# A change to a kernel

A Trainium2 kernel in raw Bass. Each change is traced through the code before it is run; then its result is given, and at the end why.

## The inputs

From the reference program:

~~~python
D_MODEL = 1024
BATCH = 1
SEQ = 512
DEPTH = 1
N_META = 16
ATTN_HEADS = 4
ATTN_HEAD_DIM = 64
ATTN_VALUE_DIM = 2 * ATTN_HEAD_DIM
ATTN_WIDTH = ATTN_HEADS * ATTN_VALUE_DIM
CONV_WIDTH = D_MODEL - ATTN_WIDTH
CONV_K = 3
MIX_WIDTH = ATTN_WIDTH + CONV_WIDTH
IN_PROJ_WIDTH = 3 * ATTN_WIDTH + 3 * CONV_WIDTH
N_EXPERTS = 16
EC_CAPACITY_FACTOR = 2
D_FF_EXPERT = 2 * D_MODEL
ROPE_THETA = 10000.0
Q_BLOCK = 128
NORM_EPS = 1e-6
DEPTH_2 = 2
CHUNK = 64
N_MEM = 256
N_A_LAYERS = DEPTH_2 // 2
N_B_LAYERS = DEPTH_2 - N_A_LAYERS
EPS = 1e-6
M_HEADS = 4
M_HEAD_DIM = D_MODEL // M_HEADS
M_WIDTH = M_HEADS * M_HEAD_DIM
CONV_W = 4
B_HEADS = 8
QK_NOPE = 128
QK_ROPE = 64
QK_HEAD = QK_NOPE + QK_ROPE
V_HEAD = 128
B_WIDTH = B_HEADS * V_HEAD
Q_LORA = 384
KV_LORA = 256
MEM_HEADS = 4
MEM_HEAD_DIM = 128
MEM_WIDTH = MEM_HEADS * MEM_HEAD_DIM
A_IN = 2 * M_WIDTH + 3 * M_WIDTH + 2 * M_HEADS + 2 * MEM_WIDTH
B_IN = Q_LORA + B_WIDTH + 2 * MEM_WIDTH
A_MIX = M_WIDTH + MEM_WIDTH
def setup_inputs(seed=0):
    out = dict(first_inputs(seed))
    for name, value in second_inputs(seed + 1).items():
        if name != "x":
            out[name + "_2"] = value
    return out
def setup_inputs(seed=0):
    import zlib
    import numpy as np
    out = dict(_drawn_inputs(seed))
    spreads = {}
    factors = {'lambda_q1': 8.0,
     'attn_subln_g': 4.578,
     'ffn_norm_g': 4.658,
     'a_norm_2': 6.581,
     'a_conv_b_2': 64.0,
     'a_ig_bias_2': 200.0,
     'a_h_norm_2': 8.0,
     'b_norm_2': 8.0,
     'b_q_lat_norm_2': 8.0,
     'b_q_gain_2': 8.0,
     'kv_norm_2': 8.0,
     'kv_lat_norm_2': 8.0,
     'k_gain_2': 8.0,
     'mem_norm_2': 8.0,
     'mem_q_gain_2': 8.0,
     'mem_k_gain_2': 8.0}
    for name, (base, spread) in spreads.items():
        noise = np.random.default_rng([zlib.crc32(name.encode()), seed]).standard_normal(out[name].shape)
        drawn = base * np.exp(spread * noise) if base else spread * noise
        out[name] = __import__('jax').numpy.asarray(drawn.astype(out[name].dtype))
    for name, factor in factors.items():
        out[name] = (out[name] * factor).astype(out[name].dtype)
    return out
~~~

## The kernel

This version passes the check below. Parts that the changes do not touch are left out, as marked.

~~~python
from contextlib import ExitStack
import numpy as np
# ... lines 3 to 8 stand in the diff
AX = mybir.AxisListType
P = 128
D = 1024
KD = D // P
META = 16
SEQ = 512
L1 = META + SEQ
TILES1 = [(i * P, min(P, L1 - i * P)) for i in range(-(-L1 // P))]
TILES2 = [(i * P, P) for i in range(SEQ // P)]
HALF1 = L1 // 2
EPS = 1e-6
LAM_INIT = 0.2
AH, AV = 4, 128
NE = 16
CAP = 2 * L1 // NE
FF = 2 * D
FH = FF // 2
ROUNDS = -(-CAP // 8)
MEM = 256
MH, MDH = 4, 256
MW = MH * MDH
MEMH, MEMD = 4, 128
BH = 8
NOPE, ROPE = 128, 64
QKH = NOPE + ROPE
QL, KVL = 384, 256
# ... lines 35 to 40 stand in the diff
PI_C = float(np.float32(TWO_PI - PI_A - PI_B))
ROUND = 12582912.0
# ... lines 43 to 53 left out
    after = (i[:, None] > i[None, :])
# ... lines 55 to 63 left out
class Steps:
    def __init__(self, sem):
        self.sem, self.count = sem, 0
    def on(self, engine):
        def step(ins):
            self.count += 1
            ins.then_inc(self.sem, 1)
            engine.wait_ge(self.sem, self.count)
        return step
class Machine:
    def __init__(self, nc, ctx, dram):
        self.nc, self.ctx, self.dram = nc, ctx, dram
        self.stage, self.stage_sems, self.cooling = 0, [], []
        self.ps = ctx.enter_context(nc.psum_tensor("ps", [P, 8, 512], F32))
        self.ring_at = 16640
        self.keep_at = self.ring_at + NSLOT * SLOT * 4
# ... lines 80 to 85 stand in the diff
        self.upto = self.masks[:, 2 * P:3 * P]
        self.after = self.masks[:, 3 * P:4 * P]
# ... lines 88 to 94 left out
        self.gpe = self.keep("gpe", [P, 2, ROPE])
        self.gate_bias = self.keep("gate_bias", [P, 2 * MH])
        self.arena = self.keep_end
        self.dve_steps = Steps(self.lasting("dve_step"))
        self.act_steps = Steps(self.lasting("act_step"))
        self.pool_steps = Steps(self.lasting("pool_step"))
        self.block_loaded = [self.lasting("block_loaded0"), self.lasting("block_loaded1")]
        self.block_free = {}
        self.sent = 0
# ... lines 104 to 110 stand in the diff
        s = self.nc.alloc_semaphore(name)
        self.stage_sems.append(s)
        return s
# ... lines 114 to 120 left out
    def at(self, name, shape, offset, dt=F32):
        return self.nc.alloc_sbuf_tensor_at(name, shape, dt, offset=offset)
    def keep(self, name, shape, dt=F32):
        t = self.at(name, shape, self.keep_end, dt)
        size = 4 * int(np.prod(shape[1:]))
        self.keep_end += -(-size // 32) * 32
        return t
    def area(self, name, shape, offset, dt=F32):
        assert self.arena + offset + 4 * int(np.prod(shape[1:])) <= 229344, name
        return self.at(name, shape, self.arena + offset, dt)
    def low(self, name, shape, offset):
        assert offset + 4 * int(np.prod(shape[1:])) <= 6 * SLOT * 4
        return self.at(name, shape, self.low_ring + offset)
    def col(self, name, k=0):
        n = self.col_of[name] + k
        return self.cols[:, n // P, n % P:n % P + 1]
    def colrange(self, name, k):
        n = self.col_of[name]
        assert n // P == (n + k - 1) // P, name
        return self.cols[:, n // P, n % P:n % P + k]
    def block_view(self, n):
        _, k, cols = self.blocks[n]
        flat = self.ring[:, 3 * (n % 2):3 * (n % 2) + 3, :].rearrange("p a b -> p (a b)")
        return flat[:, 0:k * cols].rearrange("p (k c) -> p k c", k=k)
    def send_blocks(self, sp, upto):
        while self.sent < min(upto, len(self.blocks)):
            n = self.sent
            src, k, cols = self.blocks[n]
            if n >= 2 and self.block_free[n - 2][0] == self.stage:
                sp.wait_ge(*self.block_free[n - 2][1:])
# ... lines 151 to 157 stand in the diff
            i = j if j < 8 else j - 12
            w = w_up if i % 2 else w_gate
            src = w[0, e, 2 * P * (i // 2):2 * P * (i // 2 + 1), half * FH:(half + 1) * FH]
        else:
            half = 0 if j < 12 else 1
            i = j - 8 if j < 12 else j - 20
            src = w_down[0, e, half * FH + 2 * P * i:half * FH + 2 * P * (i + 1), :]
        if len(src.shape) == 3:
# ... lines 166 to 177 stand in the diff
def wait_counted(engine, sem, value, passed):
    engine.wait_ge(sem, value)
    engine.sem_inc(passed, 1)
def spread(ap, n):
    p, k = ap.shape
    return ap.unsqueeze(2).to_broadcast([p, k, n])
def norm_stage(m, name, x, tiles, outs, temp, tail=None):
    nc, ps = m.nc, m.ps
# ... lines 186 to 188 left out
    ss = m.at(f"{name}_ss", [P, 3, nt], temp + 12 * D)
# ... lines 190 to 196 left out
    with nc.Block() as block:
# ... lines 198 to 202 left out
        def _(dve):
# ... lines 204 to 212 left out
            nc.vector.reciprocal(ss[:, 2, :], ss[:, 1, :]).then_inc(inverse_ready, 1)
            u = 0
            for t, (t0, n) in enumerate(tiles):
                for half in range(2):
                    dve.wait_ge(turned, u + 1)
                    bank = ps[:, u % 8, :].rearrange("p (k c) -> p k c", k=4)[:, :, 0:n]
# ... lines 219 to 224 left out
        def _(act):
            act.wait_ge(squared, nt)
            nc.scalar.activation(ss[:, 1, :], ss[:, 0, :], ACT.Sqrt, bias=m.eps[:, 0:1]).then_inc(root_ready, 1)
# ... lines 228 to 249 left out
class Gemm:
    def __init__(self, m, name, jobs, pairs=4):
# ... lines 252 to 255 left out
        self.units = []
        count = {"act": 0, "dve": 0}
# ... lines 258 to 267 left out
        j, u, _, _ = self.units[n]
        job = self.jobs[j]
        pair = 2 * (n % self.pairs)
        ps = self.m.ps
# ... lines 272 to 279 left out
    def products(self, pe, after=None):
        m = self.m
        for n, (j, u, _, _) in enumerate(self.units):
            job = self.jobs[j]
            w = m.block_view(self.first + j)
            k_tiles, cols = m.blocks[self.first + j][1:]
            if u == 0:
                m.wait_block(pe, self.first + j)
                if "needs" in job:
                    pe.wait_ge(*job["needs"])
            if n >= self.pairs:
                _, _, engine, count = self.units[n - self.pairs]
                pe.wait_ge(self.out[engine], count)
            act = job["act"]
            out = self.psum(n)
            if job["kind"] == "features":
                tokens = act.shape[2]
                halves = [(0, tokens)] if tokens <= 512 else [(0, tokens // 2), (tokens // 2, tokens)]
                for h, (a, b) in enumerate(halves):
                    to = out if len(halves) == 1 else out[:, h, :]
                    for k in range(k_tiles):
                        ins = pe.matmul(to, w[:, k, u * P:(u + 1) * P], act[:, k, a:b],
                                        start=(k == 0), stop=(k == k_tiles - 1))
            else:
                t0, rows = job["tiles"][u]
                for k in range(k_tiles):
                    ins = pe.matmul(out, act[:, k, t0:t0 + rows], w[:, k, :],
                                    start=(k == 0), stop=(k == k_tiles - 1))
            ins.then_inc(self.ready, 1)
            if after:
                after(pe, n)
    def take(self, which, engine, step):
        for n, (j, u, name, count) in enumerate(self.units):
# ... lines 313 to 320 left out
    def send(self, sp, ahead=2):
        self.m.send_blocks(sp, self.first + len(self.jobs) + ahead)
def setup_stage(m, h, turns, rows, names):
    nc, ps, dram = m.nc, m.ps, m.dram
# ... lines 325 to 329 left out
    cleared = m.sem("rows_cleared")
# ... lines 331 to 335 left out
    at, m.col_of, loads = 0, {}, []
    for name, src in names:
# ... lines 338 to 395 left out
    nc, ps = m.nc, m.ps
# ... lines 397 to 444 left out
def diff_attention_stage(m, qk, v, raw, mixed, at):
    nc, ps = m.nc, m.ps
    units = [(h, t) for h in range(AH) for t in range(len(TILES1))]
    e = m.area("da_e", [P, 2, 2, L1], at)
    pt = m.area("da_pt", [P, 2, len(TILES1), P], at + 16 * L1)
# ... lines 450 to 461 stand in the diff
    pt_ready = m.sem("da_pt_ready")
    summed = m.sem("da_summed")
# ... lines 464 to 468 left out
    cleared = m.sem("da_cleared")
    mixed_taken = m.sem("da_mixed_taken")
    nt = len(TILES1)
    with nc.Block() as block:
        @block.tensor
        def _(pe):
# ... lines 475 to 487 stand in the diff
                n = TILES1[t][1]
                pe.wait_ge(mixed_ready, u + 1)
# ... lines 490 to 515 left out
        def _(dve):
            step = m.dve_steps.on(dve)
            nc.vector.memset(ss[:], 1.0).then_inc(cleared, 1)
            dve.wait_ge(cleared, 1)
            step(nc.vector.tensor_scalar(m.col("subln"), m.col("subln"), 1.0 - LAM_INIT, None, ALU.mult))
            def combine(u):
# ... lines 522 to 527 left out
                nc.vector.scalar_tensor_tensor(out=e[0:n, b, 0, :], in0=e[0:n, b, 0, :], scalar=st[0:n, b, 4:5],
                                               in1=e[0:n, b, 1, :], op0=ALU.mult,
                                               op1=ALU.add).then_inc(mixed_ready, 1)
            def squares(u):
# ... lines 532 to 534 left out
                nc.vector.tensor_tensor_reduce(
                    out=junk[0:n, :], in0=o[0:n, t, h, :], in1=o[0:n, t, h, :], scale=1.0 / AV, scalar=0.0,
                    op0=ALU.mult, op1=ALU.add,
                    accum_out=ss[0:n, 0, t * AH + h:t * AH + h + 1]).then_inc(squared, 1)
                dve.wait_ge(squared, u + 1)
            for u, (h, t) in enumerate(units):
                n = TILES1[t][1]
                for i in range(2):
                    dve.wait_ge(scored, 2 * u + i + 1)
# ... lines 544 to 555 left out
            for t, (t0, n) in enumerate(TILES1):
                dve.wait_ge(o_turned, t + 1)
                bank = ps[:, t % 4, :].rearrange("p (k c) -> p k c", k=4)[:, :, 0:n]
                nc.vector.tensor_scalar(mixed[:, 0:AH, t0:t0 + n], bank, m.col("subln"), None,
                                        ALU.mult).then_inc(mixed_taken, 1)
        def after_unit(act, u):
# ... lines 562 to 567 left out
            nc.scalar.activation(pt[0:w, u % 2, 4, 0:n], ps[0:w, 5, 0:n], ACT.Copy).then_inc(pt_ready, 1)
            act.wait_ge(summed, u + 1)
            nc.scalar.activation(o[0:n, t, h, :], ps[0:n, 6 + u % 2, 0:AV], ACT.Copy).then_inc(o_ready, 1)
        @block.scalar
        def _(act):
# ... lines 573 to 586 left out
            nc.scalar.activation(ss[:, 1, :], ss[:, 0, :], ACT.Sqrt, bias=m.eps[:, 0:1]).then_inc(root, 1)
        @block.gpsimd
# ... lines 589 to 603 stand in the diff
        def f(step, u, psum):
            n = tiles[u][1]
            to = x[0:n, u, c * 512:(c + 1) * 512]
            return nc.vector.tensor_tensor(to, psum, to, ALU.add)
# ... lines 608 to 622 left out
def router_stage(m, hn, at):
    nc, ps = m.nc, m.ps
# ... lines 625 to 633 left out
    scored = m.sem("router_scored")
# ... lines 635 to 639 left out
    picks_turned = m.sem("router_picks_turned")
    with nc.Block() as block:
# ... lines 642 to 648 stand in the diff
            for t, (t0, n) in enumerate(TILES1):
                for k in range(KD):
                    ins = pe.matmul(ps[0:n, t, 0:NE], hn[:, k, t0:t0 + n], w[:, k, :],
                                    start=(k == 0), stop=(k == KD - 1))
                ins.then_inc(scored, 1)
# ... lines 654 to 660 left out
            pe.transpose(ps[0:CAP, 0, NE:2 * NE], idxf[:, 0:CAP], m.ident[0:NE, 0:NE]).then_inc(picks_turned, 1)
        @block.vector
        def _(dve):
            step = m.dve_steps.on(dve)
            step(nc.vector.memset(aff[:], 0.0))
            for t, (_, n) in enumerate(TILES1):
                dve.wait_ge(scored, t + 1)
                step(nc.vector.tensor_copy(aff[0:n, t, :], ps[0:n, t, 0:NE]))
            step(nc.vector.tensor_reduce(st[:, 0, 0:nt], aff[:], AX.X, ALU.max))
            nc.vector.tensor_tensor(aff[:], aff[:], spread(st[:, 0, 0:nt], NE), ALU.subtract).then_inc(shifted, 1)
# ... lines 671 to 673 left out
            nc.vector.tensor_tensor(aff[:], aff[:], spread(st[:, 2, 0:nt], NE), ALU.mult).then_inc(normed, 1)
# ... lines 675 to 689 left out
        def _(act):
            act.wait_ge(shifted, 1)
# ... lines 692 to 756 stand in the diff
                for k in range(KD):
                    ins = pe.transpose(ps[:, 6 + k // 4, (k % 4) * CAP:(k % 4 + 1) * CAP],
                                       hid[:, k * P:(k + 1) * P], m.ident[0:CAP, 0:CAP])
                ins.then_inc(turned, 1)
            def turn_x(count):
                pe.wait_ge(gathered, count * 16)
                for k in range(KD):
                    ins = pe.transpose(ps[:, 6 + k // 4, (k % 4) * CAP:(k % 4 + 1) * CAP],
                                       xg[:, k * P:(k + 1) * P], m.ident[0:CAP, 0:CAP])
# ... lines 766 to 838 stand in the diff
                nc.vector.tensor_copy(gate[:], m.gates[:, bass.ds(e, 1)]).then_inc(gate_ready, 1)
                dve.wait_ge(gate_ready, e + 1)
                dve.wait_ge(used, pieces)
# ... lines 842 to 857 stand in the diff
            def gather(count):
                wait_counted(pool, rows_ready, count, pool_passed)
                nc.gpsimd.indirect_dma_start(
                    out=xg[:], out_offset=None, in_=m.xhat[:],
                    in_offset=bass.IndirectOffsetOnAxis(ap=rows_in[:, 0:1], axis=0)).then_inc(gathered, 16)
            def scatter(e):
                wait_counted(pool, y_done, e + 1, pool_passed)
                nc.gpsimd.indirect_dma_start(
                    out=m.resid[:], out_offset=bass.IndirectOffsetOnAxis(ap=rows_out[:, 0:1], axis=0),
                    in_=y[:], in_offset=None, compute_op=ALU.add).then_inc(scattered, 16)
# ... lines 868 to 876 left out
def final_norm_stage(m, x, at):
# ... lines 878 to 880 left out
    ss = m.area("fin_ss", [P, 3, 4], at + 8192)
# ... lines 882 to 885 left out
    with nc.Block() as block:
        @block.sync
        def _(sp):
            for t in range(4):
                sp.dma_start(x[:, t, :], m.resid[META + t * P:META + (t + 1) * P, :]).then_inc(loaded[t], 16)
            sp.dma_start(grow[:], m.dram["final_norm_g"].unsqueeze(0).to_broadcast([P, D])).then_inc(gain_loaded, 16)
            m.send_blocks(sp, m.taken + 2)
        @block.vector
        def _(dve):
            step = m.dve_steps.on(dve)
            for t in range(4):
                dve.wait_ge(loaded[t], 16)
                nc.vector.tensor_tensor_reduce(
                    out=junk[:], in0=x[:, t, :], in1=x[:, t, :], scale=1.0 / D, scalar=0.0,
                    op0=ALU.mult, op1=ALU.add, accum_out=ss[:, 0, t:t + 1]).then_inc(squared, 1)
# ... lines 901 to 908 left out
        def _(act):
            act.wait_ge(squared, 4)
            nc.scalar.activation(ss[:, 1, :], ss[:, 0, :], ACT.Sqrt, bias=m.eps[:, 0:1]).then_inc(root, 1)
def group_norm_stage(m, name, jobs, at):
    nc, ps = m.nc, m.ps
    n_ss = sum(j["src"].shape[1] * j["src"].shape[2] for j in jobs)
    ss = m.area(f"{name}_ss", [P, 3, n_ss], at)
# ... lines 916 to 920 left out
    taken = m.sem(f"{name}_taken")
    work, c = [], 0
    for j in jobs:
        _, nt, g, width = j["src"].shape
# ... lines 925 to 927 left out
    with nc.Block() as block:
        @block.vector
        def _(dve):
# ... lines 931 to 943 left out
            for n, (j, t, g, width, c) in enumerate(work):
                dve.wait_ge(turned, n + 1)
                per = width // P
                bank = ps[:, n % 8, :].rearrange("p (k c) -> p k c", k=4)
# ... lines 948 to 966 left out
def attention_stage(m, name, units, at):
    nc, ps = m.nc, m.ps
# ... lines 969 to 971 left out
    scored = m.sem(f"{name}_scored")
# ... lines 973 to 978 left out
    taken = m.sem(f"{name}_taken")
    nu = len(units)
    with nc.Block() as block:
        @block.tensor
        def _(pe):
            def scores(u):
# ... lines 985 to 990 left out
            def turn(u):
                pe.wait_ge(ready, u + 1)
                if u >= 2:
                    pe.wait_ge(pt_ready, u - 1)
                for s in range(units[u]["width"] // P):
                    ins = pe.transpose(ps[:, 2 + u % 2, s * P:(s + 1) * P], probs[:, u % 3, s * P:(s + 1) * P],
                                       m.ident)
                ins.then_inc(turned, 1)
# ... lines 999 to 1088 left out
    padded = m.sem("ml_padded")
# ... lines 1090 to 1170 left out
def mlstm_stage(m, qk, v, gates, ht, y, at):
    nc, ps = m.nc, m.ps
    units = [(h, t) for h in range(MH) for t in range(4)]
# ... lines 1174 to 1183 left out
    ss = m.area("xl_ss", [P, 3, 4 * MH], at + 416)
# ... lines 1185 to 1193 left out
    scored = m.sem("xl_scored")
# ... lines 1195 to 1209 left out
    with nc.Block() as block:
        @block.tensor
        def _(pe):
# ... lines 1213 to 1218 left out
            def scores(u):
# ... lines 1220 to 1232 left out
            def turn(u):
                t = units[u][1]
                pe.wait_ge(p_ready, u + 1)
                if u >= 1:
                    pe.wait_ge(pt_ready, u)
                for s in range(t + 1):
                    ins = pe.transpose(ps[:, 4, s * P:(s + 1) * P], p[:, u % 2, s * P:(s + 1) * P], m.ident)
                ins.then_inc(turned, 1)
# ... lines 1241 to 1350 left out
        def _(act):
# ... lines 1352 to 1381 left out
            nc.scalar.activation(ss[:, 1, :], ss[:, 0, :], ACT.Sqrt, bias=m.eps[:, 0:1]).then_inc(root, 1)
# ... lines 1383 to 1394 left out
def rotary_stage(m, turn, at):
# ... lines 1396 to 1403 left out
    with nc.Block() as block:
# ... lines 1405 to 1410 left out
        def _(dve):
# ... lines 1412 to 1425 left out
            step(nc.vector.tensor_scalar(turn[:, 0], turn[:, 0], -2.0, 1.0, ALU.mult, ALU.add))
        @block.scalar
        def _(act):
# ... lines 1429 to 1440 stand in the diff
    turned = m.sem(f"{name}_turned")
    taken = m.sem(f"{name}_taken")
    with nc.Block() as block:
        @block.vector
# ... lines 1445 to 1450 stand in the diff
                step(tt(w[:], pe_part(t), pe_part(t), ALU.mult))
                step(nc.vector.tensor_reduce(ss[:, 3, t, :], w[:], AX.X, ALU.add))
            step(tt(ss[:, 0], ss[:, 0], ss[:, 3], ALU.add))
            ts(ss[:, 0], ss[:, 0], 1.0 / QKH, None, ALU.mult).then_inc(squared, 1)
# ... lines 1455 to 1457 left out
            for t in range(4):
# ... lines 1459 to 1474 left out
                tt(o[:, :, 32:64], o[:, :, 32:64], j, ALU.add).then_inc(ready, 1)
                dve.wait_ge(ready, t + 1)
        @block.scalar
        def _(act):
            act.wait_ge(squared, 1)
            nc.scalar.activation(ss[:, 1], ss[:, 0], ACT.Sqrt, bias=m.eps[:, 0:1]).then_inc(root, 1)
            for t in range(4):
                c = slice(t * P, (t + 1) * P)
                b = 4 * (t % 2)
                act.wait_ge(turned, t + 1)
                for half in range(2):
# ... lines 1486 to 1493 stand in the diff
                b = 4 * (t % 2)
                pe.wait_ge(ready, t + 1)
                if t >= 2:
                    pe.wait_ge(taken, t - 1)
# ... lines 1498 to 1503 left out
def two_blocks(nc, dram):
    with ExitStack() as ctx:
# ... lines 1506 to 1509 left out
        m.arena = m.keep_end
# ... lines 1511 to 1553 left out
        qk = m.area("qk1", [P, KD, L1], 20480 + feat)
        v = m.area("v1", [P, len(TILES1), AH * AV], 20480 + 2 * feat)
        at = 20480 + 2 * feat + 10240
# ... lines 1557 to 1570 left out
        def store_tokens(sp, normed, ready, stored):
            for t, (t0, n) in enumerate(TILES1):
                sp.dma_start(m.resid[t0:t0 + n, :], h[0:n, t, :]).then_inc(m.resid_stored, 16)
            for t, (t0, n) in enumerate(TILES1):
                sp.wait_ge(ready, t + 1)
                sp.dma_start(m.xhat[t0:t0 + n, :], normed[0:n, t % 2, :]).then_inc(stored[t % 2], 16)
            sp.wait_ge(m.resid_stored, 16 * len(TILES1))
            for i in range(2):
                sp.wait_ge(stored[i], 16 * len(range(i, len(TILES1), 2)))
# ... lines 1580 to 1601 left out
        qk = m.low("qk2", [P, 16, SEQ], 16384)
# ... lines 1603 to 1616 left out
        ht = m.low("ht", [P, 4, MW], 0)
        mlstm_stage(m, qk, v, gates, ht, y, work)
        m.close()
        group_norm_stage(m, "gq1", [dict(src=by_head(mq[:]), dst=mqt, gain=("mem_q", 0),
                                         factor=MEMD ** -0.5)], work)
# ... lines 1622 to 1628 left out
        qt = m.low("qt3", [P, BH, SEQ], 16384)
        kt = m.low("kt3", [P, BH, SEQ], 32768)
        v = m.area("v3", [P, 4, BH, NOPE], 32768)
        y = m.area("y3", [P, 12, SEQ], 49152)
# ... lines 1633 to 1639 stand in the diff
        norm_stage(m, "n4", x, TILES2, [(hb, "b_norm"), (hkv, "kv_norm")], m.arena + 49152)
        m.close()
# ... lines 1642 to 1650 left out
        group_norm_stage(m, "gkv", [dict(src=one_group(lat[:, :, 0:KVL]), dst=latt, gain=("kv_lat", 0),
                                         factor=1.0)], 90112)
# ... lines 1653 to 1655 left out
        def take_kv(c):
            def f(step, u, psum):
# ... lines 1658 to 1660 left out
                return act.activation(v[:, u, 2 * c:2 * c + 2, :], pair[:, :, NOPE:], ACT.Copy)
            return f
        copy_stage(m, "kvb", [job("tokens", latt, take_kv(c)) for c in range(4)])
# ... lines 1664 to 1670 stand in the diff
                                  lambda act, u, ps: act.activation(mq[:, u, :], ps, ACT.Copy))
        take_z = copies(*[lambda act, u, ps, c=c: act.activation(y[:, c + u, :], ps, ACT.Silu)
# ... lines 1673 to 1679 left out
        group_norm_stage(m, "gq2", [dict(src=one_group(qlat[:]), dst=qlt, gain=("q_lat", 0), factor=1.0),
                                    dict(src=by_head(mq[:]), dst=mqt, gain=("mem_q", 1),
                                         factor=MEMD ** -0.5)], 98304)
# ... lines 1683 to 1688 left out
        def take_q(c):
            def f(step, u, psum):
                flat = q_of(u).rearrange("p h w -> p (h w)")
                return m.nc.scalar.activation(flat[:, 512 * c:512 * (c + 1)], psum, ACT.Copy)
            return f
# ... lines 1694 to 1710 stand in the diff
        result_stage(m, x)
# ... lines 1712 to 1749 left out
~~~

## The check

Each version is built for the chip and then run in the instruction-level simulator with its race detector on. The run must end, and the outputs must be finite and agree with the reference within bounds. A version can fail by a data race, a semaphore race, a deadlock, NaN or inf, wrong values, a read of memory that it has not written, or a refusal by the build. The simulator fills memory that was never written with NaN and refuses most reads of bytes that still belong to an earlier tile. The race detector takes semaphore waits and drains, with what follows from them, as order. Queue order serves between TensorE's matmuls and transposes, except in the row-tile case below; on another engine it does not order a compute instruction's write after an earlier compute instruction's read, whatever the distance. It also counts as data races, when nothing orders them, two engines on one PSUM bank and 32-partition quadrant, reads included; two matmuls from different row tiles of one tiling mode into one bank and quadrant; and two Pool instructions in which different Q7 cores both read or both write the same 16 partitions, the cores being counted from each operand's start partition. A wait on an engine's compute instruction covers its earlier compute instructions. Most reads of SBUF or PSUM bytes last written under another tensor's name are refused, padding included.

## Change 1, to the kernel above

~~~diff
--- before.py
+++ after.py
@@ -3,6 +3,7 @@
 import concourse.bass as bass
 from concourse import mybir
 F32 = mybir.dt.float32
+F32R = mybir.dt.float32r
 U32 = mybir.dt.uint32
 ALU = mybir.AluOpType
 ACT = mybir.ActivationFunctionType
@@ -35,6 +36,7 @@
 NEG = -1.0e30
 SLOT = 2048
 NSLOT = 12
+NPIECE, NSPLIT = 6, 3
 TWO_PI = 2.0 * np.pi
 PI_A = 6.28125
 PI_B = float(np.float32(np.round((TWO_PI - PI_A) * 2 ** 19) / 2 ** 19))
@@ -80,6 +82,9 @@
         self.keep_end = self.keep_at
         self.ring = self.at("ring", [P, NSLOT, SLOT], self.ring_at)
         self.low_ring = self.ring_at + 6 * SLOT * 4
+        self.pieces = self.at("pieces", [P, NPIECE, SLOT], self.low_ring)
+        self.high = self.at("pieces_high", [P, NSPLIT, SLOT], self.ring_at, F32R)
+        self.low_part = self.at("pieces_low", [P, NSPLIT, SLOT], self.ring_at + NSPLIT * SLOT * 4, F32R)
         self.masks = self.keep("masks", [P, 7 * P + 32])
         self.ident = self.masks[:, 0:P]
         self.rot = self.masks[:, P:2 * P]
@@ -104,7 +109,7 @@
         self.taken = 0
         self.blocks = []
         self.experts_sent = 0
-        self.expert_loaded = [self.lasting(f"expert_loaded{i}") for i in range(NSLOT)]
+        self.expert_loaded = [self.lasting(f"expert_loaded{i}") for i in range(NPIECE)]
     def lasting(self, name):
         return self.ctx.enter_context(self.nc.semaphore(name))
     def sem(self, name):
@@ -151,7 +156,7 @@
             sp.dma_start(self.block_view(n), src.rearrange("(k p) c -> p k c", p=P)).then_inc(
                 self.block_loaded[n % 2], 16)
             self.sent += 1
-    def expert_load(self, sp, n, j, e, half_slot):
+    def expert_load(self, sp, j, e, slot):
         w_gate, w_up, w_down = self.dram["w_gate"], self.dram["w_up"], self.dram["w_down"]
         if j < 8 or 12 <= j < 20:
             half = 1 if j < 8 else 0
@@ -166,12 +171,12 @@
             src = src.rearrange("o (k p) c -> p (o k) c", p=P)
         else:
             src = src.rearrange("(k p) c -> p k c", p=P)
-        sp.dma_start(self.ring[:, half_slot, :].rearrange("p (k c) -> p k c", k=2), src).then_inc(
-            self.expert_loaded[half_slot], 16)
+        sp.dma_start(self.pieces[:, slot, :].rearrange("p (k c) -> p k c", k=2), src).then_inc(
+            self.expert_loaded[slot], 16)
     def send_experts(self, sp, upto):
         while self.experts_sent < upto:
             n = self.experts_sent
-            self.expert_load(sp, n, 12 + n if n < 8 else n - 8, 0, (n + 6) % NSLOT)
+            self.expert_load(sp, 12 + n if n < 8 else n - 8, 0, n % NPIECE)
             self.experts_sent += 1
     def wait_block(self, pe, n):
         pe.wait_ge(self.block_loaded[n % 2], 16 * (n // 2 + 1))
@@ -450,12 +455,14 @@
     at += 16 * L1 + 8 * len(TILES1) * P
     st = m.area("da_st", [P, 2, 8], at)
     ss = m.area("da_ss", [P, 3, len(TILES1) * AH], at + 64)
+    qz = m.area("da_qz", [P, 3, 2, P], at + 64 + 256)
     spare = m.ring_at + 10 * SLOT * 4
     o = m.at("da_o", [P, len(TILES1), AH, AV], spare)
     cw = m.at("da_conv", [P, 2, L1], spare + 4 * len(TILES1) * AH * AV)
     junk = m.at("da_junk", [P, AV], spare + 4 * len(TILES1) * AH * AV + 8 * L1)
     scored = m.sem("da_scored")
     maxed = m.sem("da_maxed")
+    q_ready = m.sem("da_q_ready")
     exped = m.sem("da_exped")
     mixed_ready = m.sem("da_weights")
     turned = m.sem("da_turned")
@@ -475,13 +482,13 @@
             def scores(u):
                 h, t = units[u]
                 t0, n = TILES1[t]
+                pe.wait_ge(q_ready, 2 * u + 3)
                 if u >= 1:
                     pe.wait_ge(exped, 2 * u)
                 for i in range(2):
-                    d = slice(64 * i, 64 * i + 64)
                     for a in range(2):
-                        ins = pe.matmul(ps[0:n, 2 * i + a, 0:HALF1], qk[d, h, t0:t0 + n],
-                                        qk[d, 4 + h, a * HALF1:(a + 1) * HALF1], start=True, stop=True)
+                        ins = pe.matmul(ps[0:n, 2 * i + a, 0:HALF1], qz[:, u % 3, i, 0:n],
+                                        qk[:, 4 + h, a * HALF1:(a + 1) * HALF1], start=True, stop=True)
                     ins.then_inc(scored, 1)
             def values(u):
                 h, t = units[u]
@@ -589,15 +596,34 @@
         def _(pool):
             step = m.pool_steps.on(pool)
             g = nc.gpsimd
-            for c in range(4):
+            g.memset(qz[:], 0.0).then_inc(q_ready, 1)
+            pool.wait_ge(q_ready, 1)
+            def queries(u):
+                h, t = units[u]
+                t0, n = TILES1[t]
+                if u >= 3:
+                    pool.wait_ge(scored, 2 * (u - 2))
+                for i in range(2):
+                    d = slice(64 * i, 64 * i + 64)
+                    g.tensor_copy(qz[d, u % 3, i, 0:n], qk[d, h, t0:t0 + n]).then_inc(q_ready, 1)
+                    pool.wait_ge(q_ready, 2 * u + i + 2)
+            def convolution(c):
                 cx, cb, cc = raw[:, c, :], raw[:, 4 + c, :], raw[:, 8 + c, :]
-                step(g.tensor_tensor(cc, cc, cx, ALU.mult))
-                step(g.tensor_scalar(cw[:, 0, :], cc, m.col("conv_w", 4 + c), None, ALU.mult))
-                step(g.tensor_scalar(cw[:, 1, :], cc, m.col("conv_w", c), None, ALU.mult))
-                step(g.tensor_tensor(cw[:, 0, 1:], cw[:, 0, 1:], cw[:, 1, 0:L1 - 1], ALU.add))
-                step(g.tensor_scalar(cw[:, 1, :], cc, m.col("conv_w", 8 + c), None, ALU.mult))
-                step(g.tensor_tensor(cw[:, 0, 0:L1 - 1], cw[:, 0, 0:L1 - 1], cw[:, 1, 1:], ALU.add))
-                step(g.tensor_tensor(mixed[:, AH + c, :], cw[:, 0, :], cb, ALU.mult))
+                yield g.tensor_tensor(cc, cc, cx, ALU.mult)
+                yield g.tensor_scalar(cw[:, 0, :], cc, m.col("conv_w", 4 + c), None, ALU.mult)
+                yield g.tensor_scalar(cw[:, 1, :], cc, m.col("conv_w", c), None, ALU.mult)
+                yield g.tensor_tensor(cw[:, 0, 1:], cw[:, 0, 1:], cw[:, 1, 0:L1 - 1], ALU.add)
+                yield g.tensor_scalar(cw[:, 1, :], cc, m.col("conv_w", 8 + c), None, ALU.mult)
+                yield g.tensor_tensor(cw[:, 0, 0:L1 - 1], cw[:, 0, 0:L1 - 1], cw[:, 1, 1:], ALU.add)
+                yield g.tensor_tensor(mixed[:, AH + c, :], cw[:, 0, :], cb, ALU.mult)
+            conv = (ins for c in range(4) for ins in convolution(c))
+            for u in range(len(units)):
+                queries(u)
+                if u >= 2:
+                    for _ in range(2):
+                        ins = next(conv, None)
+                        if ins is not None:
+                            step(ins)
 def out_stage(m, name, mixed, x, tiles, ahead=2, tail=None):
     nc = m.nc
     def take(c):
@@ -642,7 +668,7 @@
         @block.sync
         def _(sp):
             sp.dma_start(w[:], m.dram["w_router"][0].rearrange("(k p) e -> p k e", p=P)).then_inc(loaded, 16)
-            m.send_experts(sp, NSLOT)
+            m.send_experts(sp, NPIECE)
         @block.tensor
         def _(pe):
             pe.wait_ge(loaded, 16)
@@ -692,65 +718,78 @@
             nc.scalar.activation(aff[:], aff[:], ACT.Exp).then_inc(exped, 1)
 def experts_stage(m, at):
     nc, ps = m.nc, m.ps
+    PIECES = 24
+    FIRST = 8
+    AHEAD = 2
+    size = 4 * KD * CAP
     xg = m.area("ex_rows", [CAP, D], at)
-    xt = m.area("ex_xt", [P, KD, CAP], at + 4096)
-    hid = m.area("ex_hidden", [CAP, FH], at + 4096 + 2112)
-    ht = m.area("ex_ht", [P, KD, CAP], at + 8192 + 2112)
-    y = m.area("ex_y", [CAP, D], at + 8192 + 4224)
-    rows_in = m.area("ex_rows_in", [CAP, 1], at + 12288 + 4224, U32)
-    rows_out = m.area("ex_rows_out", [CAP, 1], at + 12288 + 4224 + 32, U32)
-    gate = m.area("ex_gate", [CAP, 1], at + 12288 + 4224 + 64)
-    used = m.sem("ex_slots_used")
+    hid = m.area("ex_hidden", [CAP, FH], at + 4096)
+    y = m.area("ex_y", [CAP, D], at + 8192)
+    at += 12288
+    x_part = [m.area(f"ex_x{i}", [P, KD, CAP], at + size * i, F32R) for i in range(2)]
+    h_part = [m.area(f"ex_h{i}", [P, KD, CAP], at + size * (2 + i), F32R) for i in range(2)]
+    xs = m.area("ex_x_scaled", [P, KD, CAP], at + size * 4)
+    at += 5 * size
+    rows_in = m.area("ex_rows_in", [CAP, 1], at, U32)
+    rows_out = m.area("ex_rows_out", [CAP, 1], at + 32, U32)
+    gate = m.area("ex_gate", [CAP, 1], at + 64)
+    high_done = m.sem("ex_high_done")
+    low_done = m.sem("ex_low_done")
+    used = m.sem("ex_pieces_used")
     silu_done = m.sem("ex_silu_done")
     hid_done = m.sem("ex_hidden_done")
     turned = m.sem("ex_hidden_turned")
-    ht_done = m.sem("ex_ht_done")
+    h_high = m.sem("ex_h_high")
+    h_done = m.sem("ex_h_split")
     rows_ready = m.sem("ex_rows_ready")
     gathered = m.lasting("ex_gathered")
     x_turned = m.sem("ex_x_turned")
-    xt_done = m.sem("ex_xt_done")
+    x_scaled = m.sem("ex_x_scaled")
+    x_high = m.sem("ex_x_high")
+    x_done = m.sem("ex_x_split")
     gate_ready = m.sem("ex_gate_ready")
     y_done = m.sem("ex_y_done")
     y_free = m.sem("ex_y_free")
     scattered = m.lasting("ex_scattered")
     sp_passed = m.sem("ex_sp_waits_passed")
     pool_passed = m.sem("ex_pool_waits_passed")
-    PIECES = 24
-    FIRST = 8
-    def slot(n):
-        return (n + 6) % NSLOT
+    quarter = lambda bank: bank[:, 0:4 * CAP].rearrange("p (k c) -> p k c", k=4)
     with nc.Block() as block:
         @block.sync
         def _(sp):
+            for n in range(NPIECE, 12):
+                sp.wait_ge(low_done, n - NPIECE + 1)
+                m.expert_load(sp, 12 + n if n < FIRST else n - FIRST, 0, n % NPIECE)
             with sp.Fori(0, NE - 1) as e:
                 for i in range(PIECES):
-                    wait_counted(sp, used, e * PIECES + (i + 1), sp_passed)
+                    wait_counted(sp, low_done, e * PIECES + (12 - NPIECE + 1 + i), sp_passed)
                     j = (4 + i) % PIECES
                     ahead = (4 + i) // PIECES + (1 if 12 <= j < 20 else 0)
-                    m.expert_load(sp, None, j, bass.ds(e + ahead, 1), slot(12 + i))
+                    m.expert_load(sp, j, bass.ds(e + ahead, 1), i % NPIECE)
             n = 12 + PIECES * (NE - 1)
             for j in list(range(4, 12)) + list(range(20, 24)):
-                sp.wait_ge(used, n - 11)
-                m.expert_load(sp, None, j, NE - 1, slot(n))
+                sp.wait_ge(low_done, n - NPIECE + 1)
+                m.expert_load(sp, j, NE - 1, n % NPIECE)
                 n += 1
         @block.tensor
         def _(pe):
             first_unit = 0
-            def piece_wait(n, e):
-                pe.wait_ge(m.expert_loaded[slot(n)], e * 32 + 16 * (n // NSLOT + 1))
+            def products(n, e, banks, parts, k0, start, stop):
+                pe.wait_ge(low_done, e * PIECES + (n + 1))
+                w = [x[:, n % NSPLIT, :].rearrange("p (k c) -> p k c", k=2) for x in (m.high, m.low_part)]
+                for k in range(2):
+                    for a, b in ((0, 0), (0, 1), (1, 0)):
+                        for c in range(2):
+                            ins = pe.matmul(ps[0:CAP, banks + c, :], parts[a][:, k0 + k, :],
+                                            w[b][:, k, c * 512:(c + 1) * 512],
+                                            start=start and k == 0 and a == b == 0,
+                                            stop=stop and k == 1 and a == 1)
+                ins.then_inc(used, 1)
             def gate_up(n, e, unit, turn_unit=None):
                 for i in range(8):
-                    piece_wait(n + i, e)
-                    if i == 0:
-                        if unit is not first_unit:
-                            pe.wait_ge(hid_done, unit)
-                    w = m.ring[:, slot(n + i), :].rearrange("p (k c) -> p k c", k=2)
-                    for k in range(2):
-                        for c in range(2):
-                            ins = pe.matmul(ps[0:CAP, 2 * (i % 2) + c, :], xt[:, 2 * (i // 2) + k, :],
-                                            w[:, k, c * 512:(c + 1) * 512],
-                                            start=(i < 2 and k == 0), stop=(i >= 6 and k == 1))
-                    ins.then_inc(used, 1)
+                    if i == 0 and unit is not first_unit:
+                        pe.wait_ge(hid_done, unit)
+                    products(n + i, e, 2 * (i % 2), x_part, 2 * (i // 2), i < 2, i >= 6)
                     if i == 3 and turn_unit is not None:
                         turn(turn_unit)
             def turn(unit):
@@ -766,73 +805,102 @@
                 ins.then_inc(x_turned, 1)
             def down(n, e, unit, half, next_x=None):
                 for i in range(4):
-                    piece_wait(n + i, e)
                     if i == 0:
-                        pe.wait_ge(ht_done, unit + 1)
+                        pe.wait_ge(h_done, unit + 1)
                         if half == 0:
                             pe.wait_ge(y_free, e + 1)
-                    w = m.ring[:, slot(n + i), :].rearrange("p (k c) -> p k c", k=2)
-                    for k in range(2):
-                        for c in range(2):
-                            ins = pe.matmul(ps[0:CAP, 4 + c, :], ht[:, 2 * i + k, :],
-                                            w[:, k, c * 512:(c + 1) * 512],
-                                            start=(half == 0 and i == 0 and k == 0),
-                                            stop=(half == 1 and i == 3 and k == 1))
-                    ins.then_inc(used, 1)
+                    products(n + i, e, 4, h_part, 2 * i, half == 0 and i == 0, half == 1 and i == 3)
                     if i == 0 and next_x is not None:
                         turn_x(next_x)
-            def expert(e, last):
-                n = FIRST
-                gate_up(n, e, e * 2 + 1, turn_unit=e * 2)
-                down(n + 8, e, e * 2, 0, next_x=None if last else e + 2)
-                if last:
-                    pe.wait_ge(hid_done, e * 2 + 2)
-                    turn(e * 2 + 1)
-                    down(n + 12, e, e * 2 + 1, 1)
-                else:
-                    pe.wait_ge(xt_done, e + 2)
-                    gate_up(n + 12, e, e * 2 + 2, turn_unit=e * 2 + 1)
-                    down(n + 20, e, e * 2 + 1, 1)
             turn_x(1)
-            pe.wait_ge(xt_done, 1)
+            pe.wait_ge(x_done, 1)
             gate_up(0, 0, first_unit)
             with pe.Fori(0, NE - 1) as e:
-                expert(e, False)
-            expert(NE - 1, True)
+                gate_up(FIRST, e, e * 2 + 1, turn_unit=e * 2)
+                down(FIRST + 8, e, e * 2, 0, next_x=e + 2)
+                pe.wait_ge(x_done, e + 2)
+                gate_up(FIRST + 12, e, e * 2 + 2, turn_unit=e * 2 + 1)
+                down(FIRST + 20, e, e * 2 + 1, 1)
+            e = NE - 1
+            gate_up(FIRST, e, e * 2 + 1, turn_unit=e * 2)
+            down(FIRST + 8, e, e * 2, 0)
+            pe.wait_ge(hid_done, e * 2 + 2)
+            turn(e * 2 + 1)
+            down(FIRST + 12, e, e * 2 + 1, 1)
         @block.scalar
         def _(act):
+            def high(n, e=None):
+                rounds = 16 * (n // NPIECE + 1)
+                act.wait_ge(m.expert_loaded[n % NPIECE],
+                            rounds if e is None else e * (16 * PIECES // NPIECE) + rounds)
+                if e is not None:
+                    act.wait_ge(used, e * PIECES + (n - NSPLIT + 1))
+                elif n >= NSPLIT:
+                    act.wait_ge(used, n - NSPLIT + 1)
+                nc.scalar.activation(m.high[:, n % NSPLIT, :], m.pieces[:, n % NPIECE, :],
+                                     ACT.Copy).then_inc(high_done, 1)
             def silu(pieces):
                 act.wait_ge(used, pieces)
                 nc.scalar.activation(hid[:].rearrange("p (a c) -> p a c", a=2), ps[0:CAP, 0:2, :],
                                      ACT.Silu).then_inc(silu_done, 1)
             def take_turned(unit):
                 act.wait_ge(turned, unit + 1)
-                nc.scalar.activation(ht[:].rearrange("p (a k) c -> p a (k c)", a=2), ps[:, 6:8, 0:4 * CAP],
-                                     ACT.Copy).then_inc(ht_done, 1)
+                nc.scalar.activation(h_part[0][:].rearrange("p (a k) c -> p a (k c)", a=2),
+                                     ps[:, 6:8, 0:4 * CAP], ACT.Copy).then_inc(h_high, 1)
+            for n in range(FIRST + AHEAD):
+                high(n)
             silu(FIRST)
             with act.Fori(0, NE - 1) as e:
-                take_turned(e * 2)
-                silu(e * PIECES + FIRST + 8)
-                take_turned(e * 2 + 1)
-                silu(e * PIECES + FIRST + 20)
-            take_turned(2 * NE - 2)
-            silu((NE - 1) * PIECES + FIRST + 8)
-            take_turned(2 * NE - 1)
+                for i in range(PIECES):
+                    high(FIRST + AHEAD + i, e)
+                    if i == 3:
+                        take_turned(e * 2)
+                    if i == 7:
+                        silu(e * PIECES + (FIRST + 8))
+                    if i == 15:
+                        take_turned(e * 2 + 1)
+                    if i == 19:
+                        silu(e * PIECES + (FIRST + 20))
+            base = PIECES * (NE - 1) + FIRST
+            for i in range(16):
+                if i + AHEAD < 16:
+                    high(base + AHEAD + i)
+                if i == 3:
+                    take_turned(2 * NE - 2)
+                if i == 7:
+                    silu(base + 8)
+                if i == 11:
+                    take_turned(2 * NE - 1)
         @block.vector
         def _(dve):
+            def low(n, e=None):
+                dve.wait_ge(high_done, n + 1 if e is None else e * PIECES + (n + 1))
+                nc.vector.tensor_tensor(m.low_part[:, n % NSPLIT, :], m.pieces[:, n % NPIECE, :],
+                                        m.high[:, n % NSPLIT, :].bitcast(F32), ALU.subtract).then_inc(low_done, 1)
             def next_rows(e):
                 nc.vector.tensor_copy(rows_in[:], m.rows[:, bass.ds(e, 1)]).then_inc(rows_ready, 1)
             def hidden(unit):
                 dve.wait_ge(silu_done, unit + 1)
                 h = hid[:].rearrange("p (a c) -> p a c", a=2)
                 nc.vector.tensor_tensor(h, ps[0:CAP, 2:4, :], h, ALU.mult).then_inc(hid_done, 1)
+            def split_hidden(unit):
+                dve.wait_ge(h_high, unit + 1)
+                for a in range(2):
+                    ins = nc.vector.tensor_tensor(h_part[1][:, 4 * a:4 * a + 4, :], quarter(ps[:, 6 + a, :]),
+                                                  h_part[0][:, 4 * a:4 * a + 4, :].bitcast(F32), ALU.subtract)
+                ins.then_inc(h_done, 1)
             def take_x(count):
                 dve.wait_ge(x_turned, count)
                 for a in range(2):
-                    ins = nc.vector.tensor_tensor(
-                        xt[:, 4 * a:4 * a + 4, :], ps[:, 6 + a, 0:4 * CAP].rearrange("p (k c) -> p k c", k=4),
-                        spread(m.colrange("ffn_g", KD)[:, 4 * a:4 * a + 4], CAP), ALU.mult)
-                ins.then_inc(xt_done, 1)
+                    ins = nc.vector.tensor_tensor(xs[:, 4 * a:4 * a + 4, :], quarter(ps[:, 6 + a, :]),
+                                                  spread(m.colrange("ffn_g", KD)[:, 4 * a:4 * a + 4], CAP),
+                                                  ALU.mult)
+                ins.then_inc(x_scaled, 1)
+                dve.wait_ge(x_scaled, count)
+                nc.vector.tensor_copy(x_part[0][:], xs[:]).then_inc(x_high, 1)
+                dve.wait_ge(x_high, count)
+                nc.vector.tensor_tensor(x_part[1][:], xs[:], x_part[0][:].bitcast(F32),
+                                        ALU.subtract).then_inc(x_done, 1)
             def take_y(e, pieces):
                 dve.wait_ge(y_free, e + 1)
                 nc.vector.tensor_copy(rows_out[:], m.rows[:, bass.ds(e, 1)])
@@ -842,16 +910,39 @@
                 nc.vector.tensor_scalar(y[:].rearrange("p (a c) -> p a c", a=2), ps[0:CAP, 4:6, :],
                                         gate[:, 0:1], None, ALU.mult).then_inc(y_done, 1)
             next_rows(0)
-            take_x(1)
+            for n in range(FIRST + AHEAD):
+                low(n)
+                if n == 0:
+                    take_x(1)
             hidden(0)
             with dve.Fori(0, NE - 1) as e:
-                dve.wait_ge(gathered, e * 16 + 16)
-                next_rows(e + 1)
-                hidden(e * 2 + 1)
-                take_x(e + 2)
-                hidden(e * 2 + 2)
-                take_y(e, e * PIECES + FIRST + 24)
-            hidden(2 * NE - 1)
+                for i in range(PIECES):
+                    if i == 0:
+                        dve.wait_ge(gathered, e * 16 + 16)
+                        next_rows(e + 1)
+                    low(FIRST + AHEAD + i, e)
+                    if i == 3:
+                        split_hidden(e * 2)
+                    if i == 7:
+                        hidden(e * 2 + 1)
+                    if i == 8:
+                        take_x(e + 2)
+                    if i == 15:
+                        split_hidden(e * 2 + 1)
+                    if i == 19:
+                        hidden(e * 2 + 2)
+                    if i == 23:
+                        take_y(e, e * PIECES + (FIRST + 24))
+            base = PIECES * (NE - 1) + FIRST
+            for i in range(16):
+                if i + AHEAD < 16:
+                    low(base + AHEAD + i)
+                if i == 3:
+                    split_hidden(2 * NE - 2)
+                if i == 7:
+                    hidden(2 * NE - 1)
+                if i == 11:
+                    split_hidden(2 * NE - 1)
             take_y(NE - 1, NE * PIECES)
         @block.gpsimd
         def _(pool):
@@ -1429,12 +1520,13 @@
             act.wait_ge(reduced, 1)
             nc.scalar.activation(turn[:, 0], ang[:], ACT.Sin, scale=0.5)
             nc.scalar.activation(turn[:, 1], ang[:], ACT.Sin).then_inc(sines, 1)
-def finish_stage(m, name, nope, pe_part, gpe, gain, factor, turn, nope_t, pe_t, at, ahead=None):
+def finish_stage(m, name, nope, pe_part, gpe, gain, factor, turn, nope_t, pe_t, at, x_at, padded=False):
     nc, ps = m.nc, m.ps
     junk = m.area(f"{name}_junk", [P, BH, NOPE], at)
-    x = m.area(f"{name}_pe", [P, 2, BH, ROPE], at + 4096)
-    w = m.area(f"{name}_work", [P, BH, ROPE], at + 8192)
-    ss = m.area(f"{name}_ss", [P, 4, 4, BH], at + 10240)
+    x = m.at(f"{name}_pe", [P, 2, BH, ROPE], x_at)
+    w = m.area(f"{name}_work", [P, BH, ROPE], at + 4096)
+    ss = m.area(f"{name}_ss", [P, 4, 4, BH], at + 6144)
+    cleared = m.sem(f"{name}_cleared")
     squared = m.sem(f"{name}_squared")
     root = m.sem(f"{name}_root")
     ready = m.sem(f"{name}_ready")
@@ -1445,6 +1537,8 @@
         def _(dve):
             step = m.dve_steps.on(dve)
             tt, ts = nc.vector.tensor_tensor, nc.vector.tensor_scalar
+            if padded:
+                nc.vector.memset(pe_t[:], 0.0).then_inc(cleared, 1)
             for t in range(4):
                 step(tt(junk[:], nope(t), nope(t), ALU.mult))
                 step(nc.vector.tensor_reduce(ss[:, 0, t, :], junk[:], AX.X, ALU.add))
@@ -1486,8 +1580,16 @@
                     nc.scalar.activation(nope_t[:, 4 * half:4 * half + 4, c],
                                          ps[:, b + half, :].rearrange("p (k c) -> p k c", k=4), ACT.Copy,
                                          scale=m.col(gain))
-                nc.scalar.activation(pe_t[:, :, c], ps[:, b + 2, :].rearrange("p (k c) -> p k c", k=4),
-                                     ACT.Copy).then_inc(taken, 1)
+                stacked = ps[:, b + 2, :].rearrange("p (k c) -> p k c", k=4)
+                if padded:
+                    if t == 0:
+                        act.wait_ge(cleared, 1)
+                    for i in range(2):
+                        r = slice(64 * i, 64 * i + 64)
+                        ins = nc.scalar.activation(pe_t[r, i:BH:2, c], stacked[r], ACT.Copy)
+                else:
+                    ins = nc.scalar.activation(pe_t[:, :, c], stacked, ACT.Copy)
+                ins.then_inc(taken, 1)
         @block.tensor
         def _(pe):
             for t in range(4):
@@ -1633,7 +1735,7 @@
         kn = m.area("kn", [P, 4, BH, NOPE], 49152)
         lat = m.area("lat", [P, 4, KVL + ROPE], 65536)
         kpt = m.area("kpt", [P, BH // 2, SEQ], 73728)
-        qpt = m.area("qpt", [P, BH // 2, SEQ], 81920)
+        qpt = m.area("qpt", [P, BH, SEQ], 81920)
         mq = m.area("mq3", [P, 4, MEMH * MEMD], 90112)
         latt = m.area("latt", [P, KVL // P, SEQ], 81920)
         turn = m.area("turn3", [P, 2, 4, 32], 106496)
@@ -1664,7 +1766,7 @@
         m.close()
         finish_stage(m, "fk", lambda t: kn[:, t],
                      lambda t: lat[:, t, KVL:].unsqueeze(1).to_broadcast([P, BH, ROPE]), m.gpe[:, 1, :],
-                     "k_nope", 1.0, turn, kt, kpt, 90112)
+                     "k_nope", 1.0, turn, kt, kpt, 90112, m.arena + 98304)
         m.close()
         qlat = m.area("qlat", [P, 4, QL], 81920)
         take_ql, take_mq = copies(lambda act, u, ps: act.activation(qlat[:, u, :], ps, ACT.Copy),
@@ -1694,17 +1796,16 @@
         copy_stage(m, "qup", [job("tokens", qlt, take_q(c)) for c in range(3)])
         m.close()
         finish_stage(m, "fq", lambda t: q_of(t)[:, :, 0:NOPE], lambda t: q_of(t)[:, :, NOPE:], m.gpe[:, 0, :],
-                     "q_nope", QKH ** -0.5, turn, qt, qpt, 90112)
+                     "q_nope", QKH ** -0.5, turn, qt, qpt, 98304, m.low_ring + 12288, padded=True)
         m.close()
         units = []
         for hd in range(BH):
-            r = slice(64 * (hd % 2), 64 * (hd % 2) + 64)
             for t in range(4):
                 c, w = slice(t * P, (t + 1) * P), (t + 1) * P
-                units.append(dict(scores=[(qt[:, hd, c], kt[:, hd, 0:w]), (qpt[r, hd // 2, c], kpt[r, hd // 2, 0:w])],
+                units.append(dict(scores=[(qt[:, hd, c], kt[:, hd, 0:w]), (qpt[:, hd, c], kpt[:, hd // 2, 0:w])],
                                   width=w, mask=m.chunk, values=[v[:, s, hd, :] for s in range(t + 1)],
                                   y=y[:, hd, c]))
-        attention_stage(m, "ba", units, 90112)
+        attention_stage(m, "ba", units, 98304)
         m.close()
         out_stage(m, "out3", y, x, TILES2)
         m.close()
~~~

### Trace

**Step 1. Hunks in order.**
- Constants: `F32R`, `NPIECE, NSPLIT = 6, 3`.
- `Machine`: `pieces` over ring slots 6–11, `pieces_high` over slots 0–2, `pieces_low` over slots 3–5. There are now six `expert_loaded` semaphores.
- `expert_load` and `send_experts` use slot `n % 6`.
- `diff_attention_stage`: new `qz` [P,3,2,128] and `da_q_ready`. The scores contract over 128 rows. Pool fills `qz` and interleaves the convolution.
- `router_stage`: sends pieces only up to the sixth.
- `experts_stage`: each weight piece, x and hidden is split into F32R high and low parts. Three products replace one, and the schedules of SP, PE, ACT, DVE change.
- `finish_stage`: scratch `x` moves to `x_at`, and `padded` clears and half-fills `pe_t`.
- `two_blocks`: `qpt` becomes [P,8,SEQ]. "fk", "fq" and "ba" offsets change, and the rope product uses all partitions.

**Step 2. Ring aliases.** `low_ring = ring_at + 6*SLOT*4`, so `pieces` slot n is ring slot n+6. The old first six pieces went to `(n + 6) % NSLOT`, which are the same bytes. `pieces_high` and `pieces_low` are 3×8192 bytes each and together fill slots 0–5 exactly. The old pieces 6–11 used those slots in this stage. Every new name is written under that name first: DMA writes `pieces`, ACT writes `high`, DVE writes `low_part`. The `.bitcast(F32)` reads stay on the same tensor.

**Step 3. `qz` values and order.** Is every row read by PE written? `g.memset(qz[:], 0.0)` gives q_ready 1. `queries(0)` writes rows 0–63 of i=0 (q_ready 2) and rows 64–127 of i=1 (3). PE waits `2 * u + 3` = 3 for u=0 and 41 for u=19, which is 1+2·20. The other half stays zero, so each product is one 64-row head half. For t=4, only `0:16` is read and written.

**Step 4. `qz` reuse and the Q7 cores.** At u=3, slot 0 is rewritten after `scored >= 2`, which is both matmul groups of unit 0; at u=19, `scored >= 34` covers units 0–16. The copies that start at partition 64 use other cores than the whole-tensor memset. The Trainium skill's GPSIMD page says program order does not order the cores. Here `pool.wait_ge(q_ready, 1)`, `pool.wait_ge(q_ready, 2 * u + i + 2)` and `step(ins)` put a completion wait after every Pool instruction.

**Step 5. Convolution count.** There are 4·7 = 28 instructions and 18 units with u≥2, two each, so 36 chances; all are issued. The generator issues each instruction only at `next`, after the preceding step's wait. Pool waits only for scores of u−3, while PE needs queries of u, so no cycle forms.

**Step 6. `qz` place.** `da_ss` takes 240 bytes from at+64, ending at at+304; `qz` begins at at+320 and takes 3072 bytes. The caller's `at` and the sum of the kept tensors are left out, so the total cannot be formed.

**Step 7. SP loads.** Pieces 6–11 wait low_done 1–6, with j = 18, 19, 0–3. In the loop, piece 12+i waits `24e+7+i`, which is n−6+1, in slot i%6. The tail is n = 372–383 with `n - NPIECE + 1` = 367–378. 12+360+12 = 384 pieces. Two loads never share a slot's semaphore in flight: low(n−6) follows high(n−6), which waited for its full count. ACT's count is 64e + 16(n//6+1), and four loads per slot per expert make 64.

**Step 8. Split buffers.** Could ACT overwrite `high` slot n%3 while it is in use? It waits `used >= n-2`, so piece n−3's products are finished, and these waited for low(n−3). DVE's `low_part` write waits high_done n+1, which carries the same order. `high` reaches DVE through `high_done`, and the loaded `pieces` through ACT's wait.

**Step 9. First trips.** High(0–2) run freely; high(9) needs used 7. PE waits x_done 1; DVE does low(0), then `take_x(1)`, whose x_turned needs `gather(1)` and `next_rows(0)`, both ahead. PE runs pieces 0–7. silu(8) and hidden(0) let piece 8 start on hid_done 1.

**Step 10. A loop trip, e=0.** i=3: high(13) needs used 11; take_turned(0) needs the turn after piece 11, and low(11) was issued at i=1. split_hidden(0) gives h_done 1. i=7: silu needs used 16, with low(15) done at i=5. i=8: take_x(2) needs turn_x after piece 16, and low(16) is done. i=15: the turn after piece 23 needs low(23), done at i=13. i=19: used 28 needs low(27), done at i=17. i=23: used 32 needs low(31), done at i=21. Each trip closes with PE two pieces behind.

**Step 11. Last expert.** base = 368. The loop ended at low 24·14+33 = 369, so 370–383 follow. high(383) needs used 381; piece 380 needs h_done 32, from split_hidden(31) at i=11, before low(382). The turn for it needs hid_done 32 from i=7 and piece 379. No cycle here.

**Step 12. PSUM banks 6–7.** ACT reads them in `take_turned`, then DVE after `h_high`; turn_x comes after `h_done`. The next turn comes after `pe.wait_ge(x_done, e + 2)`. `turn` for unit 2e+2 follows the h_done wait of unit 2e+1. Do gate and up banks 0–3 meet silu? `pe.wait_ge(hid_done, unit)` stands before their first write. Banks 4–5 keep the `y_free` wait.

**Step 13. x and hidden operands.** Rewriting `x_part` waits x_turned, which follows the earlier gate_up on PE. The rewrite of `xs` after its earlier read needs an order: x_done(count) was waited by PE before the later turn_x that raises x_turned(count+1). `h_part[0]` waits `turned`, after the preceding down; `h_part[1]` waits h_high. Reads of `xs` and x_part[0] on DVE have `x_scaled` and `x_high` waits.

**Step 14. Products.** `start` holds for k=0, a=b=0 on each of two banks; `stop` for k=1, a=1. high·high + high·low + low·high drops only low·low, so a rounding F32R write costs little. Both operands are F32R and N=512 is one bank. The Trainium skill gives no F32R mantissa width.

**Step 15. Padded rope query.** DVE clears [P,8,512]; ACT waits `cleared` before its first write. `pe_t[r, i:BH:2, c]` and `stacked[r]` are both 64×4×128, so head 2k+i sits on its half and the other is zero. `kpt[:, hd // 2]` is fully written and finite. One `taken` increment per t remains.

**Step 16. Moved areas.** `qpt` is 81920–98304, and fq scratch 98304–104960, below `turn` at 106496. fk scratch is 90112–96768 and x 98304–102400. fq's x is low 12288–16384, ending where `qt3` starts. The bodies behind `q_of`, `mqt` and the "ba" sizes are left out; no conflict is shown.

**Step 17. Forecast.** No printed line shows a fault. The riskiest new access is ACT's rewrite of `m.high`, closed by `act.wait_ge(used, e * PIECES + (n - NSPLIT + 1))`. The residue is unseen space and F32R rounding. The check is expected to pass.

Verdict before the run: it passes the check (chance of passing: 79 in 100).

### Result

The version passed the check.

## Why change 1 passed

A near version failed with a data race:

~~~text
RaceCondition: Serialization hazard (Pool instruction with Q7 core 0 reading SBUF partitions 64-79 then Pool instruction with Q7 core 4 reading SBUF partitions 64-79): the earlier instruction is Pool instruction #11 and engine Pool is only synchronized with Pool instructions through #5 when the current instruction issues; two Q7 cores both reading, or both writing, the same 16 SBUF partitions at the same time can corrupt data and hang the Pool engine (seen on trn2 hardware). Make the Pool engine wait for the earlier instruction's completion before it issues the current one.
Earlier instruction:
[cut]
~~~

From that version to this one:

~~~diff
--- before.py
+++ after.py
@@ -607,4 +607,5 @@
                     d = slice(64 * i, 64 * i + 64)
                     g.tensor_copy(qz[d, u % 3, i, 0:n], qk[d, h, t0:t0 + n]).then_inc(q_ready, 1)
+                    pool.wait_ge(q_ready, 2 * u + i + 2)
             def convolution(c):
                 cx, cb, cc = raw[:, c, :], raw[:, 4 + c, :], raw[:, 8 + c, :]
@@ -620,5 +621,6 @@
                 queries(u)
                 if u >= 2:
-                    for ins in (next(conv, None), next(conv, None)):
+                    for _ in range(2):
+                        ins = next(conv, None)
                         if ins is not None:
                             step(ins)
~~~

The easiest place to break is the Pool stream of `diff_attention_stage`. It now mixes `g.tensor_copy(qz[d, u % 3, i, 0:n], ...)`, which for i=1 starts at partition 64, with convolution instructions on whole tensors from partition 0. Q7 cores are counted from the operand's start partition, so core 0 reads partitions 64-79 in that copy, while core 4 reads them in a convolution. Nothing in Pool's queue order separates the two.

`pool.wait_ge(q_ready, 2 * u + i + 2)` after each copy does: with the memset counted as 1, it waits for exactly that copy.

The near version lacked this line. Its message has core 0, then core 4, reading partitions 64-79, with Pool synchronized only through #5 and the earlier instruction at #11. The pair is likely an i=1 copy and the first convolution issued after it; the message's listing is cut.

The second hunk matters separately. The tuple called `next` twice before either `step`, so two convolution instructions were issued with no wait between them. Now each is followed by its own `step`. No run shows the tuple alone.

The rule comes from the message and the stated check; the Trainium skill's GPSIMD page agrees that consecutive Pool instructions are no barrier between cores.

The trace in hindsight. The forecast was right. Step 4 decided it: it asked about the cores for copies starting at partition 64 and quoted `pool.wait_ge(q_ready, 2 * u + i + 2)` and `step(ins)`. Step 5 adds that the generator issues each instruction at its own `next`. Step 17 called the `m.high` rewrite riskiest; the near run exposed the Pool waits instead, which step 4 had closed.



Recounted: q_ready 41 at u=19, 36 chances for 28 instructions, 384 pieces, and `qpt` ending at 98304 all hold. Steps 6 and 16 leave space to unseen lines, and step 14 takes F32R rounding as small without a width. The build and the simulator run settle these doubts for the check: space, agreement within bounds and no deadlock. They show nothing of a chip run.

To carry over. When Pool instructions starting at partition 64 are mixed with ones starting at 0, and two of them both read or both write the same 16 partitions, check that a completion wait or an explicit drain stands between them, since Q7 cores are counted from the start partition. Where a generator issues instructions that conflict, check that a wait or an explicit drain follows each before the next that conflicts with it is drawn.
